# A change to a kernel

A Trainium2 kernel in raw Bass. Each change is traced through the code before it is run; then its result is given, and at the end why.

## The inputs

From the reference program:

~~~python
D_MODEL = 1024
BATCH = 1
SEQ = 512
DEPTH = 1
DN_HEADS = 4
DN_HEAD_DIM = 128
DN_WIDTH = DN_HEADS * DN_HEAD_DIM
CONV_WIDTH = 4
CHUNK = 64
SWA_HEADS = 8
SWA_KV_HEADS = 2
SWA_GROUP = SWA_HEADS // SWA_KV_HEADS
SWA_HEAD_DIM = 64
SWA_WIDTH = SWA_HEADS * SWA_HEAD_DIM
SWA_KV_WIDTH = SWA_KV_HEADS * SWA_HEAD_DIM
WINDOW = 128
MIX_WIDTH = DN_WIDTH + SWA_WIDTH
IN_SIZES = (3 * DN_WIDTH, DN_WIDTH, DN_HEADS, DN_HEADS, SWA_WIDTH, SWA_KV_WIDTH, SWA_KV_WIDTH)
IN_COLS = sum(IN_SIZES)
N_EXPERTS = 32
TOP_K = 4
D_FF = D_MODEL
SWIGLU_ALPHA = 1.702
SWIGLU_LIMIT = 7.0
MOE_BLOCK = 128
EPS = 1e-6
NEG = -1e30
DEPTH_2 = 2
GRID_W = 64
CTX_LEN = 256
Q_BLOCK = 128
ROPE_BASE = 10000.0
NEG_INF = -1e30
MLA_HEADS = 8
MLA_NOPE = 64
MLA_ROPE = 32
MLA_V = 64
MLA_Q_RANK = 256
MLA_KV_RANK = 256
GQA_HEADS = 8
GQA_KV_HEADS = 2
GQA_DIM = 64
WIN_HEADS = 8
WIN_KV_HEADS = 2
WIN_DIM = 64
CONV_CH = 512
CONV_K = 3
AB_MIX = MLA_HEADS * MLA_V + GQA_HEADS * GQA_DIM
AB_IN = sum(AB_SPLIT)
def setup_inputs(seed=0):
    out = dict(first_inputs(seed))
    for name, value in second_inputs(seed + 1).items():
        if name != "x":
            out[name + "_2"] = value
    return out
def setup_inputs(seed=0):
    import zlib
    import numpy as np
    out = dict(_drawn_inputs(seed))
    spreads = {}
    factors = {'norm1_w': 3.921,
     'dn_norm_w': 4.838,
     'q_norm_w': 8.0,
     'k_norm_w': 8.0,
     'sinks': 120.196,
     'b_router': 3.209,
     'b_up': 23.116,
     'b_down': 28.417,
     'mla_cq_gain_2': 8.0,
     'mla_ckv_gain_2': 3.037,
     'mla_q_gain_2': 8.0,
     'mla_k_gain_2': 8.0,
     'gqa_q_gain_2': 8.0,
     'gqa_k_gain_2': 8.0,
     'win_q_gain_2': 8.0,
     'win_k_gain_2': 8.0,
     'win_sink_2': 8.0,
     'norm2_w': 3.029}
    for name, (base, spread) in spreads.items():
        noise = np.random.default_rng([zlib.crc32(name.encode()), seed]).standard_normal(out[name].shape)
        drawn = base * np.exp(spread * noise) if base else spread * noise
        out[name] = jnp.asarray(drawn.astype(out[name].dtype))
    for name, factor in factors.items():
        out[name] = (out[name] * factor).astype(out[name].dtype)
    return out
~~~

## The kernel

This version passes the check below. Parts that the changes do not touch are left out, as marked.

~~~python
import numpy as np
import concourse.bass as bass
from concourse import mybir
from concourse.alu_op_type import AluOpType as ALU
from contextlib import ExitStack
F32 = mybir.dt.float32
I32 = mybir.dt.int32
U32 = mybir.dt.uint32
BF16 = mybir.dt.bfloat16
ACT = mybir.ActivationFunctionType
AX = mybir.AxisListType
EPS = 1e-6
# ... lines 13 to 15 left out
PLAN = "SPSQSSPSQSPSDPSDQPSSQP"
NTWICE, NWHOLE = PLAN.count("D"), PLAN.count("S") + PLAN.count("D")
NMOST, NMIX = NWHOLE + PLAN.count("Q"), NEXP - PLAN.count("Q")
NMAIN = NTWICE + NMOST + PLAN.count("P")
NXB = 17
NBLK = NMAIN + NXB
NSLOT_X = NSLOT + 2
NBU = 8
class Count:
    def __init__(self, sem):
        self.sem, self.n, self.base = sem, 0, 0
    def up(self, k=1):
        self.n += k
        return self.sem, k
# ... lines 30 to 35 left out
def constants():
# ... lines 37 to 40 left out
    c0 = np.concatenate([eye, np.ones((128, 128))], 1)
# ... lines 42 to 47 left out
    c1 = np.concatenate(cols, 1)
# ... lines 49 to 75 left out
def emit(nc, D, out, ctx):
# ... lines 77 to 83 left out
    ring = ctx.enter_context(nc.sbuf_tensor("ring", [128, NSLOT * 4096], F32))
    mem = ctx.enter_context(nc.sbuf_tensor("mem", [128, WORDS], F32))
    PP = [ctx.enter_context(nc.psum_tensor(f"ps{i}", [128, 1024], F32)) for i in range(4)]
    PS = [PP[b // 2][:, (b % 2) * 512:(b % 2) * 512 + 512] for b in range(8)]
# ... lines 88 to 109 left out
    sinkr = alloc(16)
# ... lines 111 to 120 left out
    MOD = dram("mod_rows", (6144,))
# ... lines 122 to 128 left out
    engines = [nc.tensor, nc.vector, nc.scalar, nc.gpsimd]
    loaded = [count(f"ring_loaded{s}") for s in range(NSLOT_X)]
    done, bank, read = {}, {}, {}
# ... lines 132 to 135 left out
    def signal(name):
        if name not in signals:
            signals[name] = count(name)
        return signals[name]
# ... lines 140 to 142 left out
    def meet(also=()):
        for e, f in zip(engines, finished):
            e.drain().then_inc(*f.up())
        for e in engines:
            for f in finished:
                e.wait_ge(*f.now())
            for t in also:
                e.wait_ge(*t)
# ... lines 151 to 177 left out
    loads = []
# ... lines 179 to 186 left out
    class Block:
        def __init__(self, col, *parts, again=False, kept=False):
            self.col, self.parts = col, parts
            self.again, self.kept = again, kept
# ... lines 191 to 210 left out
    assert sorted(b.col for b in blocks) == list(range(NMAIN))
# ... lines 212 to 254 left out
    n_first = len(loads)
# ... lines 256 to 276 left out
    def slot_of(n):
        if n < n_exp:
            return n % NSLOT
        if n < n_first:
            m = (n - n_exp) % NSLOT_X
            return (n_exp + m) % NSLOT if m < NSLOT else m
        return (n - n_first) % 3
    def slot(s):
        at = wide_at + (s - NSLOT) * 4096
        return mem[:, at:at + 4096] if s >= NSLOT else ring[:, s * 4096:(s + 1) * 4096]
    used, landed, before, taken, issued = {}, {}, {}, [0], [0]
    sums = [0] * NSLOT_X
    held = {}
    for n, parts in enumerate(loads):
        before[n] = held.get(slot_of(n), -1)
        held[slot_of(n)] = n
        sums[slot_of(n)] += 16 * len(parts)
        landed[n] = loaded[slot_of(n)].sem, sums[slot_of(n)]
# ... lines 295 to 298 left out
    def in_place(e, known, place):
        if place == 0:
            return 0
        if not known:
            e.wait_ge(*done["places"])
# ... lines 304 to 312 left out
    def load_next(e):
# ... lines 314 to 321 left out
        for dst, src in expert_load(e, *tile_of[n]) if n in tile_of else loads[n]:
            e.dma_start(dst(slot(s)), src).then_inc(*loaded[s].up(16))
    def load_on(e, upto):
        while issued[0] < upto and (before[issued[0]] < 0 or before[issued[0]] in used):
            load_next(e)
# ... lines 327 to 335 left out
    c1 = mem[:, base + 4096:base + 4096 + 1280].rearrange("p (a b) -> p a b", b=128)
# ... lines 337 to 370 left out
    def dve_modulation(e):
# ... lines 372 to 379 left out
        e.tensor_copy(modF, PS[7][:, 0:16]).then_inc(*empties("mod_columns"))
        e.wait_ge(*done["rows"])
        e.tensor_copy(VF[:, 0:n_rows], PS[4][:, 0:n_rows]).then_inc(*empties("rows"))
# ... lines 383 to 396 left out
        for k in range(1, 8, 2):
            e.wait_ge(*done["h1", k])
            e.tensor_scalar(H1[:, k, :], PS[k], A1[:, k:k + 1], modF[:, k:k + 1], ALU.mult, ALU.add).then_inc(*empties(("h1", k)))
    def act_modulation(e):
# ... lines 401 to 417 left out
        e.dma_start(c1, D["cst1"].rearrange("p (a b) -> p a b", b=128)).then_inc(*d1.up(16))
# ... lines 419 to 426 left out
        for k in range(0, 8, 2):
            e.wait_ge(*done["h1", k])
            e.activation(H1[:, k, :], PS[k], ACT.Identity, bias=modF[:, k:k + 1], scale=A1[:, k:k + 1]).then_inc(*empties(("h1", k)))
# ... lines 430 to 478 left out
    def pe_mixer(e):
# ... lines 480 to 502 left out
        def scores(h):
            p0, kv = 64 * (h % 2), h // 4
            for n in range(4):
                lo = max(n - 1, 0) * 128
# ... lines 507 to 518 left out
        def values(h):
            p0, kv = 64 * (h % 2), h // 4
# ... lines 521 to 574 left out
    def dve_mixer(e):
# ... lines 576 to 613 left out
        def split_biases(half):
            e.wait_ge(*(dbj.at(32) if half else dbi.at(16)))
# ... lines 616 to 693 left out
        for h in range(8):
            p0 = 64 * (h % 2)
# ... lines 696 to 700 left out
            e.tensor_copy(MIX[p0:p0 + 64, 4 + h // 2, :], bank["sw_v", h][p0:p0 + 64, :]).then_inc(*empties(("sw_v", h)))
        for _ in filler:
            pass
    def act_mixer(e):
# ... lines 705 to 738 left out
        def scores(h):
# ... lines 740 to 744 left out
            e.activation(m[:, 8:12], m[:, 0:4], ACT.Exp, bias=sinkr[:, h:h + 1]).then_inc(*signal("sw_exp").up())
# ... lines 746 to 811 left out
    groups = [(0, [row_parts(0, 0, 4, D["b_ada"][0, 2048 * g:2048 * g + 2048], MOD[2048 * g:2048 * g + 2048])]) for g in range(1, 3)]
    for places in ([(0, 4, 0, 0)], [(0, 2, 0, 2048), (2, 4, 1, 0)], [(0, 4, 1, 1024)]):
# ... lines 814 to 850 left out
    def pool_mods(e):
# ... lines 852 to 858 left out
        for n, q, k in mod_steps():
            if q == 3 and k:
                e.wait_ge(*emptied(("om", n)))
                for rows, bias, dst in groups[n][1]:
                    e.dma_start(dst, mrow[rows, n % 2, :]).then_inc(*dms[n % 2].up(16))
# ... lines 864 to 940 left out
    def dve_chunks(e, hp, filler):
        for n, h, i in units_of(hp):
# ... lines 943 to 946 left out
            for q in ([n - 2] if 2 <= n < 7 else [5, 6, 7] if n == 7 else []):
                e.wait_ge(*emptied(("gd", hp, q)))
                e.tensor_tensor(EE[:, q, 0:256], EE[:, q, 0:256], c1[:, 0:2, :].rearrange("p a b -> p (a b)"), ALU.mult).then_inc(*dve.up())
# ... lines 950 to 985 left out
    def pool_chunks(e, hp, filler):
# ... lines 987 to 991 left out
        for n in range(8):
            e.wait_ge(*done["l", hp, n])
            e.tensor_tensor(XX[:, n, 0:128], ZZ[:, n, :], c1[:, 9, :], ALU.mult).then_inc(*pool.up())
            e.wait_ge(*emptied(("lt", hp, n)))
            e.tensor_tensor(XX[:, n, 128:256], LT[:, n, :], c1[:, 3, :], ALU.mult).then_inc(*pool.up())
# ... lines 997 to 1001 left out
        for lv in range(1, 6):
            for n in range(8):
                e.wait_ge(*(done["x1", hp, lv, n - 4] if n >= 4 else done["x1", hp, lv - 1, n + 4] if lv > 1 else done["gd", hp, n + 4]))
                e.tensor_tensor(GM[:, n % 4, 0:128], LT[:, n, :], c1[:, 3 + lv, :], ALU.mult).then_inc(*signal("gm_level").up())
    def pe_scan(e, hp, filler):
        vn_made, state = signal("vn_made"), signal("state")
        for i in range(8):
            n_, hf = i // 2, 64 * (i % 2)
            hs = slice(hf, hf + 64)
            for a in range(2):
                if i:
                    e.wait_ge(*state.at(2 * i - 1 + a))
                    e.matmul(PS[a][:, 0:128], WT[:, a * 4 + n_, :], ST[:, a, :], start=True, stop=True).then_inc(*pe.up())
# ... lines 1015 to 1028 left out
        for a in range(2):
            e.wait_ge(*signal("o_squared").at(a + 1))
            e.wait_ge(*state.at(15 + a))
            e.matmul(PS[a], ones, onorm_sq[:, a, :], start=True, stop=True).then_inc(*pe.up())
            done["o_sum", hp, a] = pe.now()
    def dve_scan(e, hp, filler):
        for i in range(8):
            n_, hf = i // 2, 64 * (i % 2)
            hs = slice(hf, hf + 64)
            for a in range(2):
                n, vn = a * 4 + n_, VN[:, a, :]
                if i:
                    e.wait_ge(*done["ws", hp, i, a])
                    e.wait_ge(*done["o", hp, i - 1, a])
                    e.tensor_tensor(vn[hs, :], UU[hs, n, :], PS[a][hs, 0:128], ALU.subtract).then_inc(*signal("vn_made").up())
# ... lines 1044 to 1058 left out
        for a in range(2):
            r = onorm_rs[:, a, :]
            e.wait_ge(*done["o_sum", hp, a])
            e.tensor_scalar(r, PS[a], 1.0 / 128, EPS, ALU.mult, ALU.add).then_inc(*dve.up())
# ... lines 1063 to 1107 left out
    TM = alloc(2, 512)
# ... lines 1109 to 1170 left out
    def pe_out1(e):
# ... lines 1172 to 1192 left out
        e.wait_ge(*signal("masks").at(1))
# ... lines 1194 to 1203 left out
    def dve_out1(e):
# ... lines 1205 to 1249 left out
        e.tensor_tensor(MM, MM, O4[:, :, 3, :], ALU.add).then_inc(*signal("masks").up())
# ... lines 1251 to 1375 left out
    class Lane:
        def __init__(self, tag):
            (self.x_turned, self.x_copied, self.up, self.glu, self.lin, self.linear, self.gate, self.acted, self.a_turned,
             self.a_copied, self.down, self.y_copied) = [sem(f"{n}_{tag}") for n in (
                 "x_turned", "x_copied", "up", "glu", "lin", "linear", "gate", "acted", "a_turned", "a_copied", "down", "y_copied")]
            self.gathered, self.stored = [[sem(f"dma_{n}{tag}{i}") for i in range(2)] for n in ("gather", "store")]
            self.biased = [sem(f"dma_bias{tag}{i}") for i in range(NBU)]
# ... lines 1383 to 1392 left out
        for c0, rows, x, tile in parts:
# ... lines 1394 to 1421 left out
    def pe_down(e, L, i, parts):
# ... lines 1423 to 1427 left out
        for q in range(2):
# ... lines 1429 to 1434 left out
            for kk in range(4):
                k = 4 * q + kk
                for n in range(2):
                    for c0, rows, wt in wts:
                        m = e.matmul(PS[6 + n][c0:c0 + rows, :], ACTT[:, k * 128 + c0:k * 128 + c0 + rows], wt[:, kk, n * 512:n * 512 + 512],
                                     start=False, stop=(k == 7))
            m.then_inc(L.down, 1)
    def dve_copy_x(e, L, i, hh):
# ... lines 1443 to 1445 left out
        e.tensor_copy(XGT[:, i % 2, hh * 512:hh * 512 + 512], PS[4]).then_inc(L.x_copied, 1)
    def dve_swiglu(e, L, i):
# ... lines 1448 to 1450 left out
        for n in range(2):
            c = slice(n * 512, n * 512 + 512)
            e.tensor_scalar(T1[:, c], PS[n], 7.0, None, ALU.min).then_inc(L.glu, 1)
        for n in range(2):
            c = slice(n * 512, n * 512 + 512)
            e.tensor_scalar(T2[:, c], PS[2 + n], 7.0, -7.0, ALU.min, ALU.max).then_inc(L.lin, 1)
# ... lines 1457 to 1463 left out
    def dve_copy_a(e, L, i, hh):
# ... lines 1465 to 1467 left out
        e.tensor_copy(ACTT[:, hh * 512:hh * 512 + 512], PS[5]).then_inc(L.a_copied, 1)
# ... lines 1469 to 1475 left out
    def act_copy_y(e, L, i):
        e.wait_ge(L.down, 2 * (i + 1))
        if i >= 2:
            e.wait_ge(L.stored[i % 2], 16 * (i // 2))
        for n in range(2):
            e.activation(Y[:, i % 2, n * 512:n * 512 + 512], PS[6 + n], ACT.Copy).then_inc(L.y_copied, 1)
# ... lines 1482 to 1490 left out
    def pool_store(e, L, i, col):
        e.wait_ge(L.y_copied, 2 * (i + 1))
        e.dma_start(YD[col * 128:col * 128 + 128, :], Y[:, i % 2, :]).then_inc(L.stored[i % 2], 16)
    main = Lane("a")
    sequence = list(dict.fromkeys(p for b in blocks for _, _, p in b.parts))
    last_block = {p: i for i, b in enumerate(blocks) for _, _, p in b.parts}
    def pe_experts(e):
        tiles = {}
        def tile_for(place, q):
            if (place, q) not in tiles:
                n, w = take()
                assert tile_of[n] == (place, q)
# ... lines 1503 to 1505 left out
        def parts(i):
            return [(c0, rows, sequence.index(p), lambda q, p=p: tile_for(p, q)) for c0, rows, p in blocks[i].parts]
# ... lines 1508 to 1511 left out
        pe_turn_x(e, main, 0, 0)
        pe_turn_x(e, main, 0, 1)
        for what, i in expert_steps():
            def between(q):
                if q < 2 and i and not blocks[i - 1].again:
                    pe_turn_a(e, main, i - 1, q)
                if q >= 2 and i + 1 < NMAIN:
                    pe_turn_x(e, main, i + 1, q - 2)
            if what == "up":
                pe_up(e, main, i, parts(i), between)
                for q in range(4):
                    give_back(i, q, (main.up, 4 * i + q + 1))
            else:
                if blocks[i].again or i == NMAIN - 1:
                    pe_turn_a(e, main, i, 0)
                    pe_turn_a(e, main, i, 1)
                pe_down(e, main, i, parts(i))
                for q in range(2):
                    give_back(i, 4 + q, (main.down, 2 * i + q + 1))
    def dve_experts(e):
        dve_copy_x(e, main, 0, 0)
        dve_copy_x(e, main, 0, 1)
        for i in range(NMAIN):
            if i and not blocks[i - 1].again:
                dve_copy_a(e, main, i - 1, 0)
                dve_copy_a(e, main, i - 1, 1)
            if i + 1 < NMAIN:
                dve_copy_x(e, main, i + 1, 0)
                dve_copy_x(e, main, i + 1, 1)
            dve_swiglu(e, main, i)
            if blocks[i].again or i == NMAIN - 1:
                dve_copy_a(e, main, i, 0)
                dve_copy_a(e, main, i, 1)
    def act_experts(e):
        e.dma_start(XC, D["ctx_2"][0].rearrange("(t p) d -> p t d", p=128)).then_inc(*d3.up(16))
        e.dma_start(GR, row(MOD[5120:6144])).then_inc(*dgr.up(16))
        for i in range(NMAIN):
            act_gate(e, main, i)
            if i and not blocks[i - 1].again:
                act_copy_y(e, main, i - 1)
            if blocks[i].again or i == NMAIN - 1:
                act_copy_y(e, main, i)
    def pool_experts(e):
        places = {}
        def biases(x):
            p = sequence[x]
            xr = in_place(e, places, p)
            rows = BIASD[bass.ds(xr, 1)].rearrange("a k n -> (a k) n") if p else BIASD[0]
            pool_biases(e, main, x, rows, last_block[sequence[x - NBU]] if x >= NBU else None)
        def store(i):
            pool_store(e, main, i, blocks[i].col)
# ... lines 1563 to 1566 left out
        for i in range(2):
            pool_gather(e, main, i, blocks[i].col)
        for x in range(1, NBU):
            biases(x)
        for i in range(NMAIN):
            if i + 2 < NMAIN:
                pool_gather(e, main, i + 2, blocks[i + 2].col)
            if i and not blocks[i - 1].again:
                store(i - 1)
            if blocks[i].again or i == NMAIN - 1:
                store(i)
    pe_experts(nc.tensor)
    dve_experts(nc.vector)
# ... lines 1580 to 1586 stand in the diff
        def of(q):
            m = 6 * j + q
            return slot(3 + m % 4), (loaded_x[m % 4], 16 * (m // 4 + 1))
        return [(0, 128, j, of)]
    def extra_count(e):
        return e.value_load(XE[0:1, NXB:NXB + 1], min_val=0, max_val=NXB)
    def extra_end(e, j):
        for s, v in ((more.down, 2 * (j + 1)), (more.a_copied, 2 * (j + 1)), (more.y_copied, 2 * (j + 1)),
                     (more.stored[j % 2], 16 * (j // 2 + 1))):
            e.wait_ge(s, v)
        if j:
            e.wait_ge(more.stored[1 - j % 2], 16 * ((j - 1) // 2 + 1))
# ... lines 1599 to 1617 left out
    def dve_extras(e):
        def step(j):
            dve_copy_x(e, more, j, 0)
            dve_copy_x(e, more, j, 1)
            dve_swiglu(e, more, j)
            dve_copy_a(e, more, j, 0)
            dve_copy_a(e, more, j, 1)
# ... lines 1625 to 1630 stand in the diff
    def pool_extras(e):
        def step(j):
            ex = e.value_load(XE[0:1, j:j + 1], min_val=0, max_val=NEXP - 1)
            pool_gather(e, more, j, NMAIN + j)
            pool_biases(e, more, j, BIASD[bass.ds(ex, 1)].rearrange("a k n -> (a k) n"), j - NBU if j >= NBU else None)
            pool_store(e, more, j, NMAIN + j)
        each_extra(e, step)
    def sp_extras(e):
        for f in finished:
            e.wait_ge(*f.now())
        def step(j):
# ... lines 1642 to 1644 left out
            for q, parts in enumerate(up_loads(w1) + down_loads(w2)):
# ... lines 1646 to 1649 left out
                for dst, src in parts:
                    e.dma_start(dst(slot(3 + m % 4)), src).then_inc(loaded_x[m % 4], 16)
# ... lines 1652 to 1671 left out
    GTE = alloc(8, 768)
    CQ = alloc(4, 768)
    KR = alloc(6, 32)
    GKV = alloc(6, 256)
# ... lines 1676 to 1678 left out
    assert top[0] <= XC_at
    HT = alloc(8, 768, at=wide_at)
    XN = alloc(2, 1024, at=wide_at + 6144)
# ... lines 1682 to 1685 left out
    spare = ring[:, 3 * 4096:5 * 4096]
    YG = spare.rearrange("p (a n) -> p a n", n=1024)
    cq_sq, cq_rs = spare[:, 0:1536].rearrange("p (a n) -> p a n", n=768), spare[:, 1536:2304]
    R = lambda at, *dims: spare[:, at:at + int(np.prod(dims))].rearrange("p (a n) -> p a n", n=dims[1])
# ... lines 1690 to 1693 left out
    def dve_adaln_rows(e, l, i, n, XN):
        st = small[:, 8 + i:9 + i]
        e.wait_ge(*signal("rows_squared").at(n + 1))
        e.tensor_scalar(st, st, 1.0 / 1024, EPS, ALU.mult, ALU.add).then_inc(*dve.up())
        done["rows_mean", l, i] = dve.now()
        e.wait_ge(*signal("rows_root").at(n + 1))
        e.reciprocal(st, st).then_inc(*dve.up())
        e.wait_ge(*dve.now())
        e.tensor_scalar(XN[:, n % 2, :], xrow(i), st, None, ALU.mult).then_inc(*signal("rows_normed").up())
    def act_adaln_rows(e, l, i, n, XN, older):
        st = small[:, 8 + i:9 + i]
        if older is not None:
            e.wait_ge(*done["turn", l, older, 1])
        e.activation(XN[:, n % 2, :], xrow(i), ACT.Square, accum_out=st).then_inc(*signal("rows_squared").up())
        e.wait_ge(*done["rows_mean", l, i])
        e.activation(st, st, ACT.Sqrt).then_inc(*signal("rows_root").up())
    def pe_adaln_turn(e, l, i, n, XN):
        e.wait_ge(*signal("rows_normed").at(n + 1))
        for g in range(2):
            o = next_bank(e, ("ht", l, i, g))
            transposes(e, [(o[:, q * 128:q * 128 + 128], XN[:, n % 2, (4 * g + q) * 128:(4 * g + q + 1) * 128])
                           for q in range(4)]).then_inc(*pe.up())
            done["turn", l, i, g] = pe.now()
# ... lines 1717 to 1719 left out
    def act_adaln_turn(e, l, i, HT):
        mul, add = modulation_of(l, i)
        e.wait_ge(*done["turn", l, i, 0])
        for k in range(4):
            m = e.activation(HT[:, k, tok(i)], bank["ht", l, i, 0][:, k * 128:k * 128 + 128], ACT.Identity,
                             bias=add[:, k:k + 1], scale=mul[:, k:k + 1])
        m.then_inc(*empties(("ht", l, i, 0)))
    def dve_adaln_turn(e, l, i, HT):
        mul, add = modulation_of(l, i)
        e.wait_ge(*done["turn", l, i, 1])
        for k in range(4, 8):
            m = e.tensor_scalar(HT[:, k, tok(i)], bank["ht", l, i, 1][:, (k - 4) * 128:(k - 3) * 128], mul[:, k:k + 1], add[:, k:k + 1],
                                ALU.mult, ALU.add)
        m.then_inc(*empties(("ht", l, i, 1)))
# ... lines 1734 to 1737 left out
    def head_sums(e, x, H, d, st):
        x3 = x.rearrange("p (h d) -> p h d", d=d)
        s3 = rt[:, 0:H * d].rearrange("p (h d) -> p h d", d=d)
# ... lines 1741 to 1744 left out
    def head_scale(e, x, H, d, gain, scale, st):
        x3 = x.rearrange("p (h d) -> p h d", d=d)
        e.wait_ge(*dve.now())
        e.tensor_tensor(x3, x3, st.unsqueeze(2).to_broadcast([128, H, d]), ALU.mult).then_inc(*dve.up())
        yield
        e.wait_ge(*dve.now())
        e.scalar_tensor_tensor(x3, x3, scale, gain.unsqueeze(1).to_broadcast([128, H, d]), ALU.mult, ALU.mult).then_inc(*dve.up())
    def rope(e, x, H, d, off, r, i, big):
# ... lines 1753 to 1755 left out
        wide = lambda c: c.rearrange("p (a r) -> p a r", r=r).unsqueeze(1).to_broadcast([128, H, 2, r])
        cs, sn = wide(c3[:, o + i * n:o + i * n + n]), wide(c3[:, o + 4 * n + i * n:o + 4 * n + i * n + n])
        m = 2 * H * r
# ... lines 1759 to 1772 left out
    def pe_pairs_t(e, tag, src, H, tcs):
        for h in range(H // 2):
# ... lines 1775 to 1779 left out
    def act_pairs_t(e, tag, H, dst, tcs):
        for h in range(H // 2):
            for g in range(0, len(tcs), 4):
                lo, n = tcs[g] * 128, len(tcs[g:g + 4]) * 128
                e.wait_ge(*done[tag, h, g])
                e.activation(dst[:, h, lo:lo + n], bank[tag, h, g][:, 0:n], ACT.Copy).then_inc(*empties((tag, h, g)))
    def pe_twice_t(e, tag, src, H, tcs):
        for h in range(H):
# ... lines 1788 to 1792 left out
    def act_twice_t(e, tag, H, dst, tcs):
        for h in range(H):
            for g in range(0, len(tcs), 4):
                lo, n = tcs[g] * 128, len(tcs[g:g + 4]) * 128
                e.wait_ge(*done[tag, h, g])
                e.activation(dst[0:64, h, lo:lo + n], bank[tag, h, g][0:64, 0:n], ACT.Copy)
                e.activation(dst[64:128, h, lo:lo + n], bank[tag, h, g][0:64, 0:n], ACT.Copy).then_inc(*empties((tag, h, g)))
    def rows_product(e, HT, w, n0, n, i, key):
        o = next_bank(e, key)
        products(e, o[:, 0:n], [(HT[:, k, tok(i)], w[:, k, n0:n0 + n]) for k in range(8)]).then_inc(*pe.up())
        done[key] = pe.now()
    def features_product(e, HT, w, n0, lo, n, key):
        o = next_bank(e, key)
        products(e, o[:, 0:n], [(w[:, k, n0:n0 + 128], HT[:, k, lo:lo + n]) for k in range(8)]).then_inc(*pe.up())
        done[key] = pe.now()
    def act_copies(e, key, dst, n, func=ACT.Copy):
        e.wait_ge(*done[key])
        e.activation(dst, bank[key][:, 0:n], func).then_inc(*empties(key))
    tiles = (4, 5, 0, 1, 2, 3)
    def pe_layer1(e):
        def projections(i):
            for g in range(2):
                e.wait_ge(*emptied(("ht", 0, i, g)))
            rows_product(e, HT, w1, 0, 512, i, ("gq", i))
            rows_product(e, HT, w2, 0, 32, i, ("kr", i))
            rows_product(e, HT, w2, 32, 256, i, ("gkv", i))
        pe_adaln_turn(e, 0, 4, 0, XN)
        pe_adaln_turn(e, 0, 5, 1, XN)
        m1, w1 = take()
        m2, w2 = take()
        w1, w2 = x512(w1), x512(w2)
        e.wait_ge(*landed[m1])
# ... lines 1825 to 1833 stand in the diff
        w = x512(w)
        e.wait_ge(*landed[m])
        for i in range(4):
            for lo, n in span:
                features_product(e, HT, w, i * 128, lo, n, ("cq", i, lo))
        used[m] = pe.now()
        for a in range(2):
            e.wait_ge(*signal("cq_squared").at(2 * (a + 1)))
            for lo, n in span:
                o = next_bank(e, ("cq_sum", a, lo))
                products(e, o[:, 0:n], [(ones, cq_sq[:, i, lo:lo + n]) for i in range(2)]).then_inc(*pe.up())
                done["cq_sum", a, lo] = pe.now()
        for c in range(2):
# ... lines 1847 to 1849 left out
            for i in range(4):
                for lo, n in span:
                    features_product(e, HT, w, i * 128, lo, n, ("gate", c * 4 + i, lo))
# ... lines 1853 to 1855 left out
        pe_twice_t(e, "kt", lambda i: GKV[:, i, 0:128], 2, range(6))
    def dve_layer1(e):
        def combine(i):
            acc = ACC[:, i % 2, :]
            for k in range(4):
                u = i % 2 * 4 + k
                e.wait_ge(*dyg[u].at(16 * (i // 2 + 1)))
                if k == 0:
                    e.tensor_scalar(acc, YG[:, u, :], GT[:, i, 0:1], None, ALU.mult).then_inc(*dve.up())
                else:
                    e.wait_ge(*dve.now())
                    e.scalar_tensor_tensor(acc, YG[:, u, :], GT[:, i, k:k + 1], acc, ALU.mult, ALU.add).then_inc(*dve.up())
                done["yg", i, k] = dve.now()
            e.wait_ge(*dve.now())
            if i == 0:
                e.wait_ge(*dgr.at(16))
            e.tensor_tensor(acc, acc, GR, ALU.mult).then_inc(*dve.up())
            e.wait_ge(*dve.now())
            e.tensor_tensor(X[:, i, :], X[:, i, :], acc, ALU.add).then_inc(*dve.up())
            done["combined", i] = dve.now()
        def sums(i):
# ... lines 1877 to 1879 left out
            head_sums(e, GKV[:, i, 0:128], 2, 64, stats[:, 10 * i + 8:10 * i + 10])
        def norms(i):
# ... lines 1882 to 1885 left out
            whole(head_scale(e, GKV[:, i, 0:128], 2, 64, gains[:, 256:320], 1.0, st[:, 8:10]))
            if i < 4:
                whole(rope(e, GKV[:, i, 0:128], 2, 64, 0, 16, i, True))
        dve_scales(e, 0)
        e.wait_ge(*d3.at(16))
        dve_adaln_rows(e, 0, 4, 0, XN)
        dve_adaln_rows(e, 0, 5, 1, XN)
        e.wait_ge(*done["scales", 0])
# ... lines 1894 to 1905 stand in the diff
        e.tensor_scalar(stats[:, 0:60], stats[:, 0:60], 1.0 / 64, EPS, ALU.mult, ALU.add).then_inc(*dve.up())
        done["gqa_mean"] = dve.now()
        e.wait_ge(*signal("root").at(1))
        e.reciprocal(stats[:, 0:60], stats[:, 0:60]).then_inc(*dve.up())
        e.wait_ge(*dc3.at(16))
        norms(4)
        norms(5)
        for a in range(2):
            for q, (lo, n) in enumerate(span):
                r = cq_rs[:, lo:lo + n]
                e.wait_ge(*done["cq_sum", a, lo])
                e.wait_ge(*dve.now())
                e.tensor_scalar(r, bank["cq_sum", a, lo][:, 0:n], 1.0 / 256, EPS, ALU.mult, ALU.add).then_inc(*empties(("cq_sum", a, lo)))
# ... lines 1919 to 1929 left out
    def act_layer1(e):
        def copies(i):
            act_copies(e, ("gq", i), GQ[:, i, :], 512)
            act_copies(e, ("kr", i), KR[:, i, :], 32)
            act_copies(e, ("gkv", i), GKV[:, i, :], 256)
        e.dma_start(c3, D["cst3"]).then_inc(*dc3.up(16))
        e.wait_ge(*d3.at(16))
        act_adaln_rows(e, 0, 4, 0, XN, None)
        act_adaln_rows(e, 0, 5, 1, XN, None)
# ... lines 1939 to 1955 stand in the diff
            for lo, n in span:
                act_copies(e, ("cq", i, lo), CQ[:, i, lo:lo + n], n)
        e.wait_ge(*emptied(("cq", 3, 512)))
        for a in range(2):
            if a:
# ... lines 1961 to 1963 left out
            for lo, n in span:
                e.wait_ge(*emptied(("cq_sum", a, lo)))
                e.activation(cq_rs[:, lo:lo + n], cq_rs[:, lo:lo + n], ACT.Sqrt).then_inc(*signal("root").up())
        for i in range(8):
            for lo, n in span:
                act_copies(e, ("gate", i, lo), GTE[:, i, lo:lo + n], n, ACT.Silu)
        e.wait_ge(*done["gqa_normed"])
# ... lines 1971 to 1976 stand in the diff
                if i >= 2:
# ... lines 1978 to 1994 stand in the diff
                    self.units.append((g, n == len(grp[0]) - 1) + u)
# ... lines 1996 to 2002 stand in the diff
        def of(self, x):
            g = self.units[x][0]
            return [(g, j, x) + v for j, v in enumerate(self.groups[g][2])]
    def pe_attention(e, A, PB, filler, rate):
        exped, scaled, copied, taken_ = [signal(n) for n in ("exped", "scaled", "probs_copied", "values_taken")]
        units = A.units
        def score(x):
            g, end, q, ks = units[x][:4]
# ... lines 2011 to 2015 left out
            done[A.tag, "score", x] = pe.now()
        def turn_probs(x):
            n = units[x][5]
            e.wait_ge(*scaled.at(x + 1))
            if x:
                e.wait_ge(*copied.at(x))
            transposes(e, [(PP[2][:, k * 128:k * 128 + 128], PB[:, x % 2, k * 128:k * 128 + 128]) for k in range(n // 128)]).then_inc(*pe.up())
# ... lines 2023 to 2034 stand in the diff
        score(0)
        for x in range(len(units)):
            if x + 1 < len(units):
                score(x + 1)
            steps(filler, rate)
            values(A.sums[x])
            if x:
                turn_probs(x - 1)
            steps(filler, rate)
        turn_probs(len(units) - 1)
        values(A.sums["end"])
        whole(filler)
    def dve_attention(e, A, PB, filler, rate):
        units = A.units
        def masks(x):
            p = PP[x % 2]
            for n, (m, at) in enumerate(units[x][6]):
                e.wait_ge(*(dve.now() if n else done[A.tag, "score", x]))
                e.tensor_tensor(p[:, at:at + 128], p[:, at:at + 128], m, ALU.add).then_inc(*dve.up())
        def soften(x):
            lo, n, sink = units[x][4], units[x][5], units[x][7]
            m = sb[:, x % 2 * 8:x % 2 * 8 + 8]
            e.wait_ge(*done[A.tag, "score", x])
# ... lines 2058 to 2060 left out
            e.tensor_reduce(m[:, 0:1], PP[x % 2][:, lo:lo + n], AX.X, ALU.max).then_inc(*dve.up())
# ... lines 2062 to 2066 left out
            done[A.tag, "max", x] = dve.now()
        def scale(x):
            n, sink = units[x][5], units[x][7]
# ... lines 2070 to 2072 left out
                e.wait_ge(*signal("sunk").at(x + 1))
                e.tensor_tensor(m[:, 1:2], m[:, 1:2], m[:, 2:3], ALU.add).then_inc(*dve.up())
                e.wait_ge(*dve.now())
            e.reciprocal(m[:, 3:4], m[:, 1:2]).then_inc(*dve.up())
            e.wait_ge(*dve.now())
            e.tensor_scalar(PB[:, x % 2, 0:n], PB[:, x % 2, 0:n], m[:, 3:4], None, ALU.mult).then_inc(*signal("scaled").up())
# ... lines 2079 to 2087 stand in the diff
            if x + 1 < len(units):
                masks(x + 1)
            steps(filler, rate)
            scale(x)
            values(A.sums[x])
            steps(filler, rate)
        values(A.sums["end"])
        whole(filler)
    def act_attention(e, A, PB, filler, rate):
        units = A.units
        def exponentials(x):
            lo, n, sink = units[x][4], units[x][5], units[x][7]
            m = sb[:, x % 2 * 8:x % 2 * 8 + 8]
            e.wait_ge(*done[A.tag, "max", x])
            if x >= 2:
                e.wait_ge(*done[A.tag, "turn", x - 2])
            e.activation(PB[:, x % 2, 0:n], PP[x % 2][:, lo:lo + n], ACT.Exp, bias=m[:, 0:1], accum_out=m[:, 1:2]).then_inc(*signal("exped").up())
# ... lines 2105 to 2116 stand in the diff
            exponentials(x)
            steps(filler, rate)
            if x:
                copy_probs(x - 1)
            steps(filler, rate)
        copy_probs(len(units) - 1)
        whole(filler)
    def no_filler():
        return iter(())
# ... lines 2126 to 2141 stand in the diff
    top[0] = GR_at
    LQ, LK, LV = [alloc(4, 768), R(0, 4, 768)], [[alloc(2, 768), alloc(2, 768)], [LK1, R(3072, 2, 768)]], [alloc(6, 256), GKV]
    QA, KA = alloc(2, 384), alloc(2, 384)
    assert top[0] <= WORDS - 4096
    m_latent, wl = take()
# ... lines 2147 to 2229 left out
    def act_latent(e, hh):
        for what, i in latent_order():
# ... lines 2232 to 2238 left out
            elif what == "kv":
# ... lines 2240 to 2244 left out
                e.activation(LV[hh][:, i, :].rearrange("p (h d) -> p h d", d=64), kv[:, :, 64:128], ACT.Copy).then_inc(*empties(("lkv", hh, i)))
# ... lines 2246 to 2251 left out
            elif what == "turn_q":
                e.wait_ge(*done["turn_q", hh, i])
                e.activation(LQ[hh][0:96, :, tok(i)], PS[7][0:96, :].rearrange("p (h n) -> p h n", n=128), ACT.Copy).then_inc(*empties(("turn_q", hh, i)))
            elif what == "turn_k":
                e.wait_ge(*done["turn_k", hh, i])
                for a in range(2):
                    m = e.activation(LK[hh][a][0:96, :, tok(i)], PS[7][0:96, a * 256:a * 256 + 256].rearrange("p (h n) -> p h n", n=128), ACT.Copy)
                m.then_inc(*empties(("turn_k", hh, i)))
    def pool_latent(e, hh):
        for what, i in latent_order():
            if what == "kv":
                if i >= 2:
                    e.wait_ge(*done["turn_k", hh, i - 2])
# ... lines 2265 to 2287 stand in the diff
    dve_attention(nc.vector, mla1, PB, no_filler(), 2)
    act_attention(nc.scalar, mla1, PB, no_filler(), 2)
    meet()
    next_stage()
    GR, GC = R(0, 1, 1024)[:, 0, :], R(1024, 1, 1024)[:, 0, :]
    TM, XN = R(2048, 2, 512), R(3072, 2, 1024)
    top[0] = mark
    PQ = alloc(4, 512)
    PKV = alloc(6, 256)
    UP = alloc(4, 514)
    top[0] = mark + 6144
    MT = alloc(8, 512)
    YF = alloc(2, 512)
    GR1 = alloc(1024)
    assert top[0] <= mark + 14016
    HT = alloc(8, 768, at=wide_at)
    dgl = dma_count("gate3")
    def pe_out2(e):
        pe_project(e, GTE, range(6), "out2", lambda i: pe_adaln_turn(e, 1, i - 1, i - 1, XN) if i else None)
        pe_adaln_turn(e, 1, 5, 5, XN)
    def dve_out2(e):
        def between(i):
            dve_adaln_rows(e, 1, i, i, XN)
            if i:
                dve_adaln_turn(e, 1, i - 1, HT)
# ... lines 2313 to 2316 left out
        dve_adaln_turn(e, 1, 5, HT)
    def act_out2(e):
# ... lines 2319 to 2322 left out
        for i in range(6):
            e.wait_ge(*done["out2", "x", 1, i])
            act_adaln_rows(e, 1, i, i, XN, i - 2 if i >= 2 else None)
            if i:
                act_adaln_turn(e, 1, i - 1, HT)
        act_adaln_turn(e, 1, 5, HT)
# ... lines 2329 to 2331 left out
    load_on(nc.sync, len(loads))
    meet()
    next_stage()
    def pe_layer2(e):
# ... lines 2336 to 2338 left out
        for i in range(4):
            rows_product(e, HT, w, 0, 512, i, ("pq", i))
# ... lines 2341 to 2344 left out
        for i in range(6):
            rows_product(e, HT, w, 0, 256, i, ("pkv", i))
        used[m] = pe.now()
        for c in range(5):
# ... lines 2349 to 2351 left out
            for i in range(4):
                features_product(e, HT, w, i * 128, 0, 512, ("cd", c, i))
# ... lines 2354 to 2356 left out
        pe_twice_t(e, "wkt", lambda i: PKV[:, i, 0:128], 2, range(6))
    def dve_layer2(e):
        def norms(i):
# ... lines 2360 to 2362 left out
            whole(head_scale(e, PKV[:, i, 0:128], 2, 64, gains[:, 384:448], 1.0, stats[:, 2 * i:2 * i + 2]))
            if i < 4:
                whole(rope(e, PKV[:, i, 0:128], 2, 64, 0, 16, i, True))
        for i in range(6):
# ... lines 2367 to 2370 left out
            head_sums(e, PKV[:, i, 0:128], 2, 64, stats[:, 2 * i:2 * i + 2])
# ... lines 2372 to 2387 left out
        for i in range(4):
# ... lines 2389 to 2400 left out
            e.tensor_tensor(MT[:, 4 + i, :], MT[:, 4 + i, :], y, ALU.mult).then_inc(*dve.up())
            done["conv2", i] = dve.now()
        for i in range(4):
            e.wait_ge(*emptied(("cd", 4, i)))
            e.wait_ge(*done["conv2", i])
            e.tensor_tensor(MT[:, 4 + i, :], MT[:, 4 + i, :], YF[:, i % 2, :], ALU.mult).then_inc(*dve.up())
            done["gated2", i] = dve.now()
    def act_layer2(e):
        for i in range(4):
            act_copies(e, ("pq", i), PQ[:, i, :], 512)
        for i in range(6):
            act_copies(e, ("pkv", i), PKV[:, i, :], 256)
        e.wait_ge(*done["win_mean"])
        e.activation(stats[:, 0:44], stats[:, 0:44], ACT.Sqrt).then_inc(*signal("root").up())
        for i in range(4):
            act_copies(e, ("cd", 0, i), MT[:, 4 + i, :], 512)
# ... lines 2417 to 2419 left out
        for i in range(4):
            act_copies(e, ("cd", 3, i), MT[:, i, :], 512, ACT.Silu)
# ... lines 2422 to 2427 left out
        act_pairs_t(e, "wqt", 8, QT, range(4))
        act_twice_t(e, "wkt", 2, KT, range(6))
    def pool_layer2(e):
        e.memset(UP, 0.0).then_inc(*signal("up_zero").up())
    QT, KT = R(0, 4, 512), R(2048, 2, 768)
    pe_layer2(nc.tensor)
    dve_layer2(nc.vector)
    act_layer2(nc.scalar)
    pool_layer2(nc.gpsimd)
# ... lines 2437 to 2463 stand in the diff
    meet()
    next_stage()
    TM = YF
    do = dma_count("out")
    pe_project(nc.tensor, MT, range(4), "out3")
# ... lines 2469 to 2479 left out
def build(nc, arrays):
    D = {}
    for n, a in arrays.items():
        D[n] = nc.dram_tensor("in_" + n, a.shape, F32, kind="ExternalInput").ap()
# ... lines 2484 to 2494 left out
~~~

## The check

Each version is built for the chip and then run in the instruction-level simulator with its race detector on. The run must end, and the outputs must be finite and agree with the reference within bounds. A version can fail by a data race, a semaphore race, a deadlock, NaN or inf, wrong values, a read of memory that it has not written, or a refusal by the build. The simulator fills memory that was never written with NaN and refuses most reads of bytes that still belong to an earlier tile.

## Change 1, to the kernel above

~~~diff
--- before.py
+++ after.py
@@ -1580,7 +1580,8 @@
     act_experts(nc.scalar)
     pool_experts(nc.gpsimd)
     load_on(nc.sync, n_first + 3)
-    meet([(main.stored[0], 16 * (NMAIN - NMAIN // 2)), (main.stored[1], 16 * (NMAIN // 2))])
+    all_stored = [(main.stored[0], 16 * (NMAIN - NMAIN // 2)), (main.stored[1], 16 * (NMAIN // 2))]
+    meet()
     more = Lane("x")
     loaded_x = [sem(f"ring_loaded_x{s}") for s in range(4)]
     def x_parts(j):
@@ -1625,6 +1626,9 @@
         each_extra(e, step)
     def act_extras(e):
         def step(j):
+            if j == 0:
+                for t in all_stored:
+                    e.wait_ge(*t)
             act_gate(e, more, j)
             act_copy_y(e, more, j)
         each_extra(e, step)
@@ -1825,9 +1829,10 @@
         e.wait_ge(*landed[m2])
         for i in (4, 5):
             projections(i)
-        for i in range(4):
-            pe_adaln_turn(e, 0, i, 2 + i, XN)
-        for i in range(4):
+        pe_adaln_turn(e, 0, 0, 2, XN)
+        for i in range(4):
+            if i < 3:
+                pe_adaln_turn(e, 0, i + 1, 3 + i, XN)
             projections(i)
         used[m1] = used[m2] = pe.now()
         m, w = take()
@@ -1894,12 +1899,14 @@
         dve_adaln_turn(e, 0, 4, HT)
         dve_adaln_turn(e, 0, 5, HT)
         combine(0)
-        dve_adaln_rows(e, 0, 0, 2, XN)
-        for i in range(4):
-            if i < 3:
-                combine(i + 1)
-                dve_adaln_rows(e, 0, i + 1, 3 + i, XN)
-            dve_adaln_turn(e, 0, i, HT)
+        combine(1)
+        for i in range(4):
+            dve_adaln_rows(e, 0, i, 2 + i, XN)
+            if i:
+                dve_adaln_turn(e, 0, i - 1, HT)
+            if i < 2:
+                combine(i + 2)
+        dve_adaln_turn(e, 0, 3, HT)
         for i in tiles:
             sums(i)
         e.wait_ge(*dve.now())
@@ -1939,17 +1946,22 @@
         e.wait_ge(*done["scales", 0])
         act_adaln_turn(e, 0, 4, HT)
         act_adaln_turn(e, 0, 5, HT)
-        for i in (4, 5):
-            copies(i)
-        e.wait_ge(*done["combined", 0])
-        act_adaln_rows(e, 0, 0, 2, XN, 4)
-        for i in range(4):
-            if i < 3:
-                e.wait_ge(*done["combined", i + 1])
-                act_adaln_rows(e, 0, i + 1, 3 + i, XN, 5 if i == 0 else i - 1)
+        def rows_of(i):
+            e.wait_ge(*done["combined", i])
+            act_adaln_rows(e, 0, i, 2 + i, XN, 4 + i if i < 2 else i - 2)
+        for t in all_stored:
+            e.wait_ge(*t)
+        copies(4)
+        rows_of(0)
+        copies(5)
+        rows_of(1)
+        for i in range(4):
             act_adaln_turn(e, 0, i, HT)
-        for i in range(4):
-            copies(i)
+            if i < 2:
+                rows_of(i + 2)
+            if i:
+                copies(i - 1)
+        copies(3)
         e.wait_ge(*done["gqa_mean"])
         e.activation(stats[:, 0:60], stats[:, 0:60], ACT.Sqrt).then_inc(*signal("root").up())
         for i in range(4):
@@ -1971,6 +1983,8 @@
         act_pairs_t(e, "qt", 8, QT, range(6))
         act_twice_t(e, "kt", 2, KT, range(6))
     def pool_layer1(e):
+        for t in all_stored:
+            e.wait_ge(*t)
         for i in range(4):
             for k in range(4):
                 n, u = i * 4 + k, i % 2 * 4 + k
@@ -1978,17 +1992,20 @@
                     e.wait_ge(*done["yg", i - 2, k])
                 e.indirect_dma_start(YG[:, u, :], None, YD,
                                      bass.IndirectOffsetOnAxis(ap=DEST[:, n:n + 1], axis=0)).then_inc(*dyg[u].up(16))
-    QT, KT, PTM = R(0, 4, 768), R(3072, 2, 768), R(4608, 6, 512)
-    PTC = spare[:, 7680:8192].rearrange("p (k n) -> p k n", n=256)
+    QT, KT = R(0, 4, 768), R(3072, 2, 768)
+    PTM = [b[:, 0:3072].rearrange("p (k n) -> p k n", n=512) for b in (spare[:, 4608:], slot(1))]
+    PTC = [b[:, 3072:3584].rearrange("p (k n) -> p k n", n=256) for b in (spare[:, 4608:], slot(1))]
+    n_late = n_first + 7
+    assert slot_of(n_late) == 1
     pe_layer1(nc.tensor)
     dve_layer1(nc.vector)
     act_layer1(nc.scalar)
     pool_layer1(nc.gpsimd)
-    load_on(nc.sync, len(loads))
+    load_on(nc.sync, n_late)
     meet()
     next_stage()
     class Heads:
-        def __init__(self, tag, groups):
+        def __init__(self, tag, groups, rate):
             self.tag, self.groups, self.units = tag, groups, []
             for g, grp in enumerate(groups):
                 for n, u in enumerate(grp[0]):
@@ -1996,7 +2013,7 @@
             self.sums = {}
             todo = []
             for x, u in enumerate(self.units):
-                self.sums[x], todo = todo[:2], todo[2:]
+                self.sums[x], todo = todo[:rate], todo[rate:]
                 if x and self.units[x - 1][1]:
                     todo += self.of(x - 1)
             self.sums["end"] = todo + self.of(len(self.units) - 1)
@@ -2023,12 +2040,13 @@
             done[A.tag, "turn", x] = pe.now()
         def values(sums):
             for g, j, x, k, v, c0, c1 in sums:
-                buf, vals, (p0, dst) = A.groups[g][1], A.groups[g][2], A.groups[g][4]
+                bufs, vals = A.groups[g][1], A.groups[g][2]
                 if j == 0:
                     e.wait_ge(*copied.at(x + 1))
                     if g:
                         e.wait_ge(*taken_.at(g))
-                m = e.matmul(PS[6][p0:p0 + 64, c0:c1], v, buf[:, k, c0:c1], start=(j == 0), stop=(j == len(vals) - 1))
+                for a in range(2):
+                    m = e.matmul(PS[6][64 * a:64 * a + 64, c0:c1], v[a], bufs[a][:, k, c0:c1], start=(j == 0), stop=(j == len(vals) - 1))
                 if j == len(vals) - 1:
                     m.then_inc(*pe.up())
                     done[A.tag, "values", g] = pe.now()
@@ -2079,9 +2097,9 @@
         def values(sums):
             for g, j, x, k, v, c0, c1 in sums:
                 if j == len(A.groups[g][2]) - 1:
-                    n, (p0, dst) = A.groups[g][3], A.groups[g][4]
+                    n, dst = A.groups[g][3], A.groups[g][4]
                     e.wait_ge(*done[A.tag, "values", g])
-                    e.tensor_tensor(dst, dst, PS[6][p0:p0 + 64, 0:n], ALU.mult).then_inc(*signal("values_taken").up())
+                    e.tensor_tensor(dst, dst, PS[6][:, 0:n], ALU.mult).then_inc(*signal("values_taken").up())
         masks(0)
         for x in range(len(units)):
             soften(x)
@@ -2105,12 +2123,12 @@
             if sink is not None:
                 e.activation(m[:, 2:3], m[:, 0:1], ACT.Exp, bias=sink).then_inc(*signal("sunk").up())
         def copy_probs(x):
-            g, end, c, places = units[x][0], units[x][1], units[x][8], units[x][9]
+            g, end, c, places, a = units[x][0], units[x][1], units[x][8], units[x][9], units[x][10]
             e.wait_ge(*done[A.tag, "turn", x])
             if g >= 2:
                 e.wait_ge(*done[A.tag, "values", g - 2])
             for k0, k1, to in places:
-                m = e.activation(A.groups[g][1][:, to:to + k1 - k0, c * 128:c * 128 + 128],
+                m = e.activation(A.groups[g][1][a][:, to:to + k1 - k0, c * 128:c * 128 + 128],
                                  PP[2][:, k0 * 128:k1 * 128].rearrange("p (k n) -> p k n", n=128), ACT.Copy)
             m.then_inc(*signal("probs_copied").up())
         for x in range(len(units)):
@@ -2126,16 +2144,17 @@
     half = lambda h: slice(64 * (h % 2), 64 * (h % 2) + 64)
     def dense(H, qs, kts, vals, tile):
         groups = []
-        for h in range(H):
-            q, k, p0 = qs(h), kts(h), 64 * (h % 2)
-            units = [(q[:, i * 128:i * 128 + 128], [(k[:, 0:512], 0), (k[:, 512:768], 512)], 0, 768, [], None, i,
-                      [(0, 6, 0)]) for i in range(4)]
-            groups.append((units, PTM, [(j, vals(h, j), 0, 512) for j in range(6)], 512,
-                           (p0, GTE[p0:p0 + 64, tile + h // 2, 0:512])))
-            units = [(q[:, i * 128:i * 128 + 128], [(k[:, 512:768], 512)], 512, 256, [], None, i - 4, [(0, 2, 0)])
-                     for i in (4, 5)]
-            groups.append((units, PTC, [(j, vals(h, 4 + j), 0, 256) for j in range(2)], 256,
-                           (p0, GTE[p0:p0 + 64, tile + h // 2, 512:768])))
+        for m in range(H // 2):
+            main, late = [], []
+            for a in range(2):
+                q, k = qs(2 * m + a), kts(2 * m + a)
+                main += [(q[:, i * 128:i * 128 + 128], [(k[:, 0:512], 0), (k[:, 512:768], 512)], 0, 768, [], None, i,
+                          [(0, 6, 0)], a) for i in range(4)]
+                late += [(q[:, i * 128:i * 128 + 128], [(k[:, 512:768], 512)], 512, 256, [], None, i - 4, [(0, 2, 0)], a)
+                         for i in (4, 5)]
+            both = lambda j: (vals(2 * m, j), vals(2 * m + 1, j))
+            groups.append((main, PTM, [(j, both(j), 0, 512) for j in range(6)], 512, GTE[:, tile + m, 0:512]))
+            groups.append((late, PTC, [(j, both(4 + j), 0, 256) for j in range(2)], 256, GTE[:, tile + m, 512:768]))
         return groups
     gq_ = GQ.rearrange("p a n -> p (a n)")
     PB, LK1 = [gq_[:, a * 1536:a * 1536 + 1536].rearrange("p (a n) -> p a n", n=768) for a in range(2)]
@@ -2265,23 +2284,23 @@
                 e.tensor_copy(KA[:, i % 2, :].rearrange("p (h d) -> p h d", d=96)[:, :, 64:96],
                               KR[:, i, :].unsqueeze(1).to_broadcast([128, 4, 32])).then_inc(*signal("kr_copied").up())
     gqa = Heads("gqa", dense(8, lambda h: QT[half(h), h // 2, :], lambda h: KT[half(h), h // 4, :],
-                             lambda h, k: GKV[:, k, 128 + 64 * (h // 4):192 + 64 * (h // 4)], 4))
+                             lambda h, k: GKV[:, k, 128 + 64 * (h // 4):192 + 64 * (h // 4)], 4), 2)
     pe_attention(nc.tensor, gqa, PB, pe_latent(nc.tensor, 0), 1)
     dve_attention(nc.vector, gqa, PB, dve_latent(nc.vector, 0), 1)
     act_attention(nc.scalar, gqa, PB, act_latent(nc.scalar, 0), 1)
     pool_latent(nc.gpsimd, 0)
-    load_on(nc.sync, len(loads))
+    load_on(nc.sync, n_late)
     meet()
     next_stage()
     def mla(hh):
         return Heads(f"mla{hh}", dense(4, lambda h: LQ[hh][0:96, h, :], lambda h: LK[hh][h // 2][0:96, h % 2, :],
-                                       lambda h, k: LV[hh][:, k, h * 64:h * 64 + 64], hh * 2))
+                                       lambda h, k: LV[hh][:, k, h * 64:h * 64 + 64], hh * 2), 2)
     mla0, mla1 = mla(0), mla(1)
     pe_attention(nc.tensor, mla0, PB, pe_latent(nc.tensor, 1), 2)
     dve_attention(nc.vector, mla0, PB, dve_latent(nc.vector, 1), 2)
     act_attention(nc.scalar, mla0, PB, act_latent(nc.scalar, 1), 2)
     pool_latent(nc.gpsimd, 1)
-    load_on(nc.sync, len(loads))
+    load_on(nc.sync, n_late)
     meet()
     next_stage()
     pe_attention(nc.tensor, mla1, PB, no_filler(), 2)
@@ -2437,27 +2456,30 @@
     load_on(nc.sync, len(loads))
     meet()
     next_stage()
-    PTW = [HT.rearrange("p a n -> p (a n)")[:, a * 3072:a * 3072 + 3072].rearrange("p (k n) -> p k n", n=512) for a in range(2)]
+    assert slot_of(len(loads) - 3) == 2
+    ht = HT.rearrange("p a n -> p (a n)")
+    PTW = [b[:, 0:3072].rearrange("p (k n) -> p k n", n=512) for b in (ht, ht[:, 3072:], spare[:, 5120:], slot(2))]
     PB = R(3584, 2, 768)
     wmp, wmn = c3[:, 384:512], c3[:, 512:640]
     def windows():
         groups = []
-        for h in range(8):
-            q, k, p0 = QT[half(h), h // 2, :], KT[half(h), h // 4, :], 64 * (h % 2)
+        for m in range(4):
             units = []
-            for n in range(4):
+            for a, n in [(a, n) for a in range(2) for n in range(4)]:
+                q, k = QT[half(a), m, :], KT[half(a), m // 2, :]
                 lo, hi = max(n - 1, 0), min(n + 2, 4)
                 L = (hi - lo) * 128
                 at = 512 - L
                 masks = ([(wmp, at)] if n else []) + ([(wmn, 384)] if n < 3 else [])
-                units.append((q[:, n * 128:n * 128 + 128], [(k[:, lo * 128:hi * 128], at), (k[:, 512:768], 512)],
-                              at, L + 256, masks, sinkr[:, 8 + h:9 + h], n, [(0, hi - lo, lo), (hi - lo, hi - lo + 2, 4)]))
-            v = lambda j: PKV[:, j, 128 + 64 * (h // 4):192 + 64 * (h // 4)]
+                units.append((q[:, n * 128:n * 128 + 128], [(k[:, lo * 128:hi * 128], at), (k[:, 512:768], 512)], at, L + 256,
+                              masks, sinkr[:, 8 + 2 * m + a:9 + 2 * m + a], n, [(0, hi - lo, lo), (hi - lo, hi - lo + 2, 4)], a))
+            v = lambda j: (PKV[:, j, 128 + 64 * (m // 2):192 + 64 * (m // 2)],) * 2
             vals = [(j, v(j), 0, 512) for j in (4, 5)] \
                 + [(j, v(j), max(j - 1, 0) * 128, min(j + 2, 4) * 128) for j in range(4)]
-            groups.append((units, PTW[h % 2], vals, 512, (p0, MT[p0:p0 + 64, h // 2, :])))
+            bufs = PTW[0:2] if m % 2 == 0 else PTW[2:4]
+            groups.append((units, bufs, vals, 512, MT[:, m, :]))
         return groups
-    win = Heads("win", windows())
+    win = Heads("win", windows(), 1)
     pe_attention(nc.tensor, win, PB, no_filler(), 1)
     dve_attention(nc.vector, win, PB, no_filler(), 1)
     act_attention(nc.scalar, win, PB, no_filler(), 1)
~~~

### Trace

1. The hunks, in order.
 - After the experts: `meet()` loses the waits on `main.stored`, kept in `all_stored`.
 - `act_extras`, `act_layer1`, `pool_layer1`: each gains waits on `all_stored`.
 - Layer 1 on PE, DVE, ACT: turns, rows, combines and copies are interleaved anew (XN, HT, the bank rotation).
 - `PTM`/`PTC`: two buffers each, in `spare[:, 4608:]` and `slot(1)`. Loads stop at `n_late = n_first + 7`.
 - `Heads`: a `rate`; bufs, values and dst become pair-wide (PS[6], GTE, MT).
 - `dense`, `windows`: groups by head pair. `PTW`: four buffers, two new ones in `spare[:, 5120:]` and `slot(2)`.

2. Removed waits: who touches Y or YD while main stores fly? In the extras the writer of Y is `act_copy_y(e, more, j)`, which follows the `j == 0` wait on the same queue. Extra stores go to rows `NMAIN + j` of YD, disjoint from the main ones. If no extra runs, `act_layer1` and `pool_layer1` still wait. The counts 16*(NMAIN - NMAIN//2) and 16*(NMAIN//2) are those of even and odd stores, and Lane "x" owns other semaphores. The gathers of YD come after the wait on Pool.

3. Could layer 1 overwrite Y before ACT waits? Before the wait ACT writes XN and HT. They start at `wide_at` and span 6144 + 2048 = 8192 words, exactly the two wide slots, so not Y. GQ, KR and GKV are written after the wait. DVE writes ACC only after `dyg`, which Pool raises after its own wait, so that order is transitive. The address of c3 is left out.

4. XN reuse. n = 2+i, so slot i%2. `rows_of(0)` waits for turn 4, `rows_of(1)` for turn 5, `rows_of(2)` for turn 0, `rows_of(3)` for turn 1: each is the previous holder. Signals run 4, 5, 0, 1, 2, 3 on both sides, so `.at(n + 1)` gives 3, 4, 5, 6.

5. Deadlock in the new interleaving? DVE: combine 0, 1, rows 0, combine 2, rows 1, turn 0, combine 3, rows 2, turn 1, rows 3, turn 2, turn 3. ACT: copies 4, rows 0, copies 5, rows 1, turn 0, rows 2, turn 1, rows 3, copies 0, turn 2, copies 1, turn 3, copies 2, copies 3.
 - First: ACT rows 0 needs `rows_mean` 0, behind combine 1, whose gathers (u = 4..7) need no earlier release.
 - Middle: ACT rows 2 needs `rows_mean` 2, behind DVE turn 0 and combine 3. PE turn 0 needs only `rows_normed` 3, and Pool waits for `yg` 1, already done.
 - Last: PE turn 3 needs `rows_normed` 6 and older banks. With an eight-bank rotation its two banks last held gq0 and kr0, copied before ACT turn 2. A six-bank rotation asks for gkv0 and the first ht2 bank, also emptied before ACT turn 3. No cycle appears.

6. Tuple positions. A unit becomes (g, end, q, ks, lo, n, masks, sink, c, places, a), so `units[x][10]` is a. Groups hold (units, bufs, vals, n, dst), and index 4 is dst. `both` and `v` are called while m is current.

7. PSUM in `values`. For a = 0 partitions 0-63 are written, for a = 1 64-127, each with `start=(j == 0)` in one bank. The Trainium skill's page on PSUM says that `first_mm` clears the bank only in the quadrants written, so the halves do not clear each other. Output starts 0 and 64 are legal column tiles. One increment on the second matmul suffices, since matmuls complete in order. The DVE multiply has one PSUM input and one SBUF input, both 128 partitions.

8. Scheduling. Dense: a main group ends at E; its six sums at rate 2 run at E+2, E+3, E+4; the late group occupies E+1..E+4 and the next user of PTM starts at E+5. Windows: six sums at rate 1 run at E+2..E+7, and the pair is reused from E+9. `copied.at(E + 1)` comes from ACT step E+1, and PE turned E in its step E+1. `taken_.at(g)` is met by the DVE's matching list. At the end, `turn_probs(last)` precedes `values("end")`. Nothing locks.

9. Space. `spare` is 8192 words: 4608+3072+512 = 8192. `slot(1)` holds 3584 of 4096. Windows: QT 0-2048, KT to 3584, PB to 5120, `PTW[2]` 5120-8192 exactly. HT gives 2 x 3072 = 6144.

10. Head mapping: `KT[half(a), m // 2, :]` equals h//4 for h = 2m+a; the sink column is 8+2m+a; GTE tile+m equals tile + h//2. The values match the former ones.

11. `slot(2)` in windows. The last slot 2 load is `len(loads) - 3`, consumed in layer 2, and a `meet()` precedes. The last two loads fall in slots 0 and 1.

12. `slot(1)` in the attention. Load n_first+4 was its tenant, released by PE in layer 1. The next tenant, n_first+7, is not issued on SP until `load_on(nc.sync, len(loads))` after out2. Does SP itself wait for mla1 to stop using `PTM[1]`? `meet` covers four engines and not SP, and `used` of load n_first+4 is reached before gqa begins. If that were the sole wait, load 7 would race with ACT's copies and PE's reads. The body of `load_next` (314 to 321) and that of `next_stage` are left out. First loads into the wide slots have `before` = -1 although that memory was scratch earlier, so SP must get an order after a stage from somewhere outside `used`. Whether it applies here stays open.

13. Weighing. The stage order, banks, buffers and counts close. The riskiest new access is the DMA of load n_first+7 into `slot(1)` against `PTM[1]`. The `n_late` limit puts its issue after the last `meet`'s emission, but the run-time wait on SP lies in an unprinted line. No printed line shows a certain failure, so a pass is the forecast, with a data race at that DMA as the main alternative.

Verdict before the run: it passes the check (chance of passing: 63 in 100).

### Result

The version failed with a data race.

~~~text
RaceCondition: Single-core race (core 0)
WRITE(ring) without proper synchronization with prior op WRITE(ring) that updates ring_loaded1 to 608, but this WRITE only waited on ring_loaded1 >= 592. The prior op is SDMA packets on HWDGE queue of SP (qSPDynamicHW) engines 0,1,2,3,4,5,6,7,8,9,10,11,12,13,14,15 (#265 on engine 0).
Prior Instruction I-20299 :  SP DMACopy wait:S[pe_step]>=580 out=[dt.float32@ring_set+4096:[[20480, 128], [512, 8], [1, 512]]] in=[dt.float32@in_ab_w_out_2_set+512:[[1024, 128], [131072, 8], [1, 512]]] queue=qSPDynamicHW mode=Copy oob_is_err=True cce_op=AluOpType.bypass single_packet=False ant_dge_precooked=True  update:S[ring_loaded1]+=16
Current Instruction I-17872 : ACT Activation wait:S[pe_step]>=608 out=[dt.float32@ring_set+4096:[[20480, 128], [512, 6], [1, 128]]] in=[dt.float32@ps2_set:[[1024, 128], [1, 768]], 0, 1, 0] func=ActivationFunctionType.Copy  update:S[probs_copied]++1
~~~

## Trying a fix

Step 12 names it: I-20299 is load n_first+7 into `slot(1)`, raising `ring_loaded1` to 608 after only `pe_step>=580`; I-17872 is ACT's write to `PTM[1]`. SP must wait for the drains of the `meet()` after mla1, the buffer's last stage; it then still serves out2.

~~~diff
--- before.py
+++ after.py
@@ -2308,4 +2308,6 @@
     act_attention(nc.scalar, mla1, PB, no_filler(), 2)
     meet()
+    for f in finished:
+        nc.sync.wait_ge(*f.now())
     next_stage()
     GR, GC = R(0, 1, 1024)[:, 0, :], R(1024, 1, 1024)[:, 0, :]
~~~

Each engine's `finished` count follows its drain, so every access to `PTM[1]` precedes the load of n_first+7 in SP's queue. The mla1 stage needs no load beyond n_first+6, already issued, so no cycle forms, and `sp_extras` waits in the same form. Windows use `slot(2)` after its last tenant and a `meet()`. The remaining risk is a second fault in out2, layer 2 or the windows, hidden by the early stop. Chance of passing: 87 in 100.

The patched version passed the check.

The pass confirms that a wait on SP before load n_first+7 orders it after the accesses to `PTM[1]`; that I-20299 is this load rests on left-out lines. The patch cures the fault; it was not run on a chip. "SP must wait for the drains" is too strong: PE's last mla1 product comes after every copy, so a wait for it would do. Given up is overlap of that load with the later drains.

## Why change 1 failed

The rule comes from the message and the printed waits: a DMA and an ACT write to the same SBUF bytes need an order at run time. Before the change both buffers lay in `spare`, slots 3 and 4, which `(n - n_first) % 3` never reaches. A chip would be harmed too: the Trainium skill's architecture page calls unsynchronized concurrent access a real hazard, and weights or probabilities could be overwritten.

The trace in hindsight. Step 12 found the exact pair, then left the matter open by assuming that SP "must get an order after a stage from somewhere outside `used`", inferred from the wide slots. No printed line gives that order.

Step 13 then leaned on "after the last `meet`'s emission", but emission order in Python holds back no queue that has no wait. Its clause that the run-time wait on SP "lies in an unprinted line" was false: the message shows the load issued after only `pe_step>=580`, with no order against ACT's write. The printed lines pointed the other way: `engines` omits `nc.sync`, and the old code called `load_on(nc.sync, len(loads))` before the attention, so loads were meant to run ahead of stages. The patched version adds the missing wait on SP.

Steps 8, 9 and 11 hold. In step 11 the last load of slot 2 is consumed in layer 2 and a `meet` follows, so the windows need no such wait.

To carry over. When scratch moves into a slot of a load ring, find the run-time wait on the DMA-issuing engine that covers the last scratch access. A barrier among the compute engines that leaves that engine out, or a later place in the program text, does not supply it.
